# A change to a kernel

A Trainium2 kernel in raw Bass. Each change is traced through the code before it is run; then its result is given, and at the end why.

## The inputs

From the reference program:

~~~python
D_MODEL = 1024
BATCH = 1
SEQ = 256
DEPTH = 2
N_A_LAYERS = (DEPTH + 1) // 2
N_B_LAYERS = DEPTH - N_A_LAYERS
HEAD_DIM = 64
MEM_HEADS = 4
MEM_WIDTH = MEM_HEADS * HEAD_DIM
PRIMARY_WIDTH = D_MODEL - MEM_WIDTH
B_HEADS = PRIMARY_WIDTH // HEAD_DIM
CONV_CH = PRIMARY_WIDTH
CONV_WIDTH = 31
D_FF = 256 * ((8 * D_MODEL // 3 + 255) // 256)
MOBA_BLOCK = 256
MOBA_TOPK = 3
Q_CHUNK = 16
ROPE_THETA = 500000.0
ROPE_DIM = HEAD_DIM // 4
EPS = 1e-6
DEPTH_2 = 1
N_HEADS_A = 4
HEAD_DIM_A = 64
W_A = N_HEADS_A * 2 * HEAD_DIM_A
N_HEADS_B = 4
HEAD_DIM_B = D_MODEL // 8
W_B = N_HEADS_B * HEAD_DIM_B
CONV_W = 4
Q_BLOCK = 128
MLSTM_CHUNK = 64
N_IN = 4 * W_A + 5 * W_B + 2 * N_HEADS_B + 2 * D_MODEL
_drawn_inputs = setup_inputs
def setup_inputs(seed=0):
    out = dict(first_inputs(seed))
    for name, value in second_inputs(seed + 1).items():
        if name != "x":
            out[name + "_2"] = value
    return out
def setup_inputs(seed=0):
    import zlib
    import numpy as np
    out = dict(_drawn_inputs(seed))
    spreads = {}
    factors = {'ffn1_norm_g': 7.608,
     'mix_norm_g': 7.482,
     'mem_norm_g': 8.0,
     'mem_q_norm_g': 8.0,
     'mem_k_norm_g': 8.0,
     'ffn2_norm_g': 8.0,
     'a_ln_g': 48.816,
     'a_ln_b': 41.936,
     'kv_norm_g': 35.354,
     'k_norm_g': 35.449,
     'b_q_norm_g': 40.296,
     'norm_a_2': 197.76,
     'a_dw_bias': 8.0,
     'norm_pre_2': 8.0,
     'norm_post_2': 64.0,
     'b_if_2': 8.0,
     'conv_qk_2': 56.433,
     'lambda_qk_2': 8.0,
     'norm_b_2': 64.0,
     'w_a_2': 2.699,
     'w_b_2': 6.522}
    for name, (base, spread) in spreads.items():
        noise = np.random.default_rng([zlib.crc32(name.encode()), seed]).standard_normal(out[name].shape)
        drawn = base * np.exp(spread * noise) if base else spread * noise
        out[name] = __import__('jax').numpy.asarray(drawn.astype(out[name].dtype))
    for name, factor in factors.items():
        out[name] = (out[name] * factor).astype(out[name].dtype)
    return out
~~~

## The kernel

This version passes the check below. Parts that the changes do not touch are left out, as marked.

~~~python
from contextlib import ExitStack
import concourse.bass as bass
import numpy as np
from concourse import mybir
F32 = mybir.dt.float32
F32R = mybir.dt.float32r
BF16 = mybir.dt.bfloat16
I32 = mybir.dt.int32
ALU = mybir.AluOpType
ACT = mybir.ActivationFunctionType
AX = mybir.AxisListType.X
D = 1024
S = 256
# ... lines 14 to 24 left out
KLIN, QLIN, VLIN, WO1 = 234, 242, 250, 258
# ... lines 26 to 37 left out
def wide(ap, axis, n):
    v = ap.unsqueeze(axis)
    shape = list(v.shape)
    shape[axis] = n
    return v.broadcast_to(shape)
# ... lines 43 to 46 left out
def in_pairs(ap):
    return ap.rearrange("p (a b) -> p a b", a=2)
def in_heads(ap, d=64):
    return ap.rearrange("p (h d) -> p h d", d=d)
# ... lines 51 to 74 left out
    def now(self, event):
        assert self.events[self.n] == event, (self.events[self.n], event)
        self.n += 1
        return self.sem, self.by
    def at(self, event):
        return self.sem, self.value[event]
class Steps:
    def __init__(self, sem):
        self.sem, self.n = sem, 0
    def tick(self):
        self.n += 1
        return self.sem, 1
    def last(self):
# ... lines 88 to 90 left out
def weight_plan():
# ... lines 92 to 114 left out
    wo, wkv, mkv = [("w_o", l) for l in range(2)], ("w_kv", None), [("w_mem_kv", l) for l in range(2)]
# ... lines 116 to 151 left out
def buffers(nc, ctx):
    B = Space()
    def sb(name, shape, dt=F32, c=ctx):
        return c.enter_context(nc.sbuf_tensor(name, shape, dt))
    B.psum = ctx.enter_context(nc.psum_tensor("psum", [128, 8, 512], F32))
    B.bank = [B.psum[:, i, :] for i in range(8)]
    B.raw = sb("raw", [128, RAW, SLOT])
    B.whi = sb("whi", [128, SPLIT, SLOT + BESIDE], F32R)
    B.wlo = sb("wlo", [128, SPLIT, SLOT + BESIDE], F32R)
    B.acc = sb("acc", [128, 512])
    B.sqb = sb("sqb", [128, 2, 512])
    B.rowr = sb("rowr", [128, 2, S])
    B.identb = sb("identb", [128, 128], BF16)
# ... lines 165 to 168 left out
    B.maskb = sb("maskb", [128, 128], BF16)
    B.ident4 = sb("ident4", [128, 32])
    B.mhalf = sb("mhalf", [128, 16])
    x1, r1 = activations(1)
    B.x = [x0, x1]
    B.xh, B.xl = ([x[:, :, e, :] for x in (x0, x1)] for e in range(2))
    B.rh, B.rl = ([x[:, :, e, :] for x in (r0, r1)] for e in range(2))
    B.first = sb("first", [128, 80 + 8 * S])
    B.gcol = B.first[:, 0:80].rearrange("p (k g) -> p k g", k=8)
    B.hT = B.first[:, 80:80 + 8 * S].rearrange("p (k n) -> p k n", k=8)
    B.ident = sb("ident", [128, 128])
    B.ones = sb("ones", [128, 128])
    B.upper = sb("upper", [128, 128])
    B.alib = sb("alib", [128, 2, 4, S], BF16)
    B.hg = sb("hg", [128, 6, 64])
    B.small = sb("small", [128, 320])
    B.kTm = [sb(f"kTm{i}", [128, 2, S]) for i in range(2)]
    B.mkv2 = sb("mkv2", [128, 2, 2, 512])
    B.mkv = [B.mkv2[:, 0], B.mkv2[:, 1]]
    B.htmp = sb("htmp", [128, 2, 512])
# ... lines 189 to 199 left out
    mm = ExitStack()
    B.mem = sb("memt", [128, 8, S], F32, mm)
    B.memr = B.mkv2[:].rearrange("p l t n -> p l (t n)")
# ... lines 203 to 205 left out
    mx = ExitStack()
# ... lines 207 to 219 left out
    A.pbuf = [flat(B.htmp[:]), flat(A.sg[:])]
    A.ptbuf = [flat(A.gr[:]), flat(B.htmp[:])]
    mx.close()
    F1 = ffn_space(1)
    M = B.b = Space()
    kv = ExitStack()
    M.kT = sb("kT", [128, 6, S], F32, kv)
    M.vn = sb("vn", [128, 2, 768], F32, kv)
    M.cs = sb("cs", [128, 2, 2, 8], F32, kv)
    M.posi = sb("posi", [128, 2, 1], I32, kv)
    M.posf = sb("posf", [128, 2], F32, kv)
    M.freq = sb("freq", [128, 8], F32, kv)
    M.ang = sb("ang", [128, 2, 2, 8], F32, kv)
    M.rd = sb("rd", [128, 2, 2, 8], F32, kv)
    sb("even", [128, 20], F32, kv)
    F2 = ffn_space(2)
    mx = ExitStack()
    M.kn = sb("kn", [128, 2, 768], F32, mx)
    M.qn = sb("qn", [128, 2, D], F32, mx)
    M.rtmp = sb("rtmp1", [128, 2, 4, 96], F32, mx)
# ... lines 240 to 246 stand in the diff
    F3 = ffn_space(3)
    B.ffn = [F0, F1, F2, F3]
    T = B.t = Space()
    mx = ExitStack()
# ... lines 251 to 263 left out
    T.pbuf = sb("pb2", [128, 3, 512], F32, mx)
    T.ptbuf = sb("pt2", [128, 2, 256], F32, mx)
# ... lines 266 to 273 left out
def signals(nc, ctx):
    s = Space()
    def sig(name, events, by=1):
        return Signal(ctx.enter_context(nc.semaphore(name)), events, by)
    def steps(name):
        return Steps(ctx.enter_context(nc.semaphore(name)))
    T2 = range(2)
# ... lines 281 to 283 left out
    jobs = [("a", i) for i in range(2)] + [("b", i) for i in range(8)]
# ... lines 285 to 298 left out
    s.consts = sig("consts", ["ones", "ident", "upper", "identb", "mask", "half", "alib", "ident4"])
    s.fills = sig("fills", ["hc", "freq", "qk"])
    s.rstd = sig("rstd", [("n", 0), ("mem", 0), ("mem", 1), ("k0", 0), ("k0", 1), ("n", 1), ("qm", 0),
                          ("qm", 1), "ln", ("n", 2), ("k1", 0), ("k1", 1), ("n", 3), ("n", 4), ("kn", 0), ("kn", 1),
                          ("q", 0), ("q", 1), ("n", 5), ("n", 6), "ya", ("yb", 0), ("yb", 1),
                          ("out", 0), ("out", 1)])
# ... lines 305 to 311 stand in the diff
    s.pe_c = sig("pe_mix_c", ["gt", "F"] + [("xrow", t, j) for t in T2 for j in T2])
    s.zo0 = sig("zo_first_tile", range(3))
    s.att_s = sig("att_scores", jobs + jobs2)
    s.att_t = sig("att_turned", jobs + jobs2)
    s.att_v = sig("att_values", jobs + jobs2)
    s.tail = sig("out_sums", [(t, j) for t in T2 for j in T2])
    s.hi = sig("w_hi", range(SLOTS))
    s.hi0 = sig("first_hi", ["half"])
    gens = [("f0", c) for c in range(8)]
    gens += [(g, c) for g in ("mem0", "mem1") for c in range(8)]
    gens += [("m0", c) for c in range(8)]
    gens += [("o0", t, 0) for t in T2] + [("o0", c) for c in LN_ORDER]
# ... lines 324 to 335 stand in the diff
    s.g_hi = sig("ffn_hi", ffn_pairs)
    s.msq = sig("mem_squares", T2)
    s.a_sig = sig("conv_gate", range(3))
    s.cv_act = sig("conv_pe_out", CONV_PE)
    s.qm = sig("qm_rows", T2)
    s.kv = sig("mem_kv_rows", [(l, t) for l in T2 for t in T2])
    s.kT0 = sig("kT_mem", [(l, t) for l in T2 for t in T2])
    s.qT0 = sig("qT_mem", ["all"])
    s.mem_p = sig("mem_p", jobs[0:2])
# ... lines 345 to 351 left out
    s.rows_act = sig("rows_act", [("kn", 0), ("kn", 1), ("vn", 0), ("vn", 1)])
# ... lines 353 to 380 left out
                               ("q", 0), ("q", 1)])
    s.head = sig("heads", [("k0", 0), ("k0", 1), ("qm", 0), ("qm", 1), ("k1", 0), ("k1", 1), ("kn", 0), ("kn", 1),
                           ("qn", 0), ("qn", 1)])
    s.mx = sig("att_max", jobs + jobs2)
# ... lines 385 to 390 stand in the diff
    s.ln_v = sig("ln_var", ["all"])
    s.ln_mul = sig("ln_mul", LN_ORDER)
    s.ang = sig("rotary_angle", ["all"])
    s.rows_dve = sig("rows_dve", [(g, t) for t in T2 for g in ("q1", "q0")] + [("vn", 0), ("vn", 1)])
# ... lines 395 to 405 left out
    s.dve_step = steps("dve_step")
# ... lines 407 to 411 left out
def tensor_engine(nc, B, s):
    pe = nc.tensor
    bank, psum, rh, rl, ident, ones = B.bank, B.psum, B.rh, B.rl, B.ident, B.ones
    xh, xl = B.xh + B.rh[0:1], B.xl + B.rl[0:1]
    MA, MB, MC = B.a, B.b, B.t
    def mm(o, l, r, start, stop):
        return pe.matmul(o, l, r, start=start, stop=stop, skip_group_check=True)
# ... lines 419 to 423 left out
        for n, (at, b) in enumerate(NORM):
# ... lines 425 to 451 left out
    def part(x, slot, b, ks, start, stop, gen=None):
# ... lines 453 to 479 left out
    def pair(xi, k0, slot, b, ks, start, stop, gen=None):
# ... lines 481 to 493 left out
    def cols(x, K, slot, b, gen=None):
        for i, k0 in enumerate(range(0, K, 4)):
            part(x, slot + i, b, range(k0, min(K, k0 + 4)), k0 == 0, k0 + 4 >= K, gen)
    def first_use(sig, gen, c):
        if gen == "ffn":
            return
        if gen == "o0":
            if c < 6:
                pe.wait_ge(*sig.at((gen, c)))
# ... lines 503 to 510 stand in the diff
        elif gen == "mg":
            if c % 2 == 0:
                pe.wait_ge(*sig.at((gen, c // 2)))
        else:
            pe.wait_ge(*sig.at((gen, c)))
    def rows_steps(x, gen, K, slot, n, banks, tail=0, first=None, free=None):
# ... lines 517 to 544 left out
        for _ in rows_steps(*a, **k):
# ... lines 546 to 550 left out
        for tt in range(2):
# ... lines 552 to 560 left out
    def turn(src, n, gen, tt, ready, banks):
        pe.wait_ge(*ready)
        for i, c in enumerate(range(0, n, 4)):
# ... lines 564 to 566 left out
            t.then_inc(*s.pe_T.now((gen, tt, i)))
# ... lines 568 to 651 left out
        for tt in range(2):
# ... lines 653 to 674 left out
    def mix_a():
# ... lines 676 to 714 left out
        pe.wait_ge(*s.x_lo.at(("o0", 0, 0)))
        pe.wait_ge(*s.ln_sum.at("all"))
        for tt in range(2):
# ... lines 718 to 722 left out
        for _ in gm:
# ... lines 724 to 734 left out
        for tt in range(2):
# ... lines 736 to 740 left out
    def mem_turn(i):
# ... lines 742 to 749 left out
        t.then_inc(*s.att_t.now(("a", i)))
# ... lines 751 to 759 left out
    def pair_scores(i):
        b = 4 * (i % 2)
        if i >= 2:
            pe.wait_ge(*s.exp.at(("b", i - 2)))
        kw = (128 if i < 6 else S, S)
        for tt in (1, 0):
            for h in range(2):
                q = slice(64 * h, 64 * h + 64)
                k = MB.kT[q, i, 0:kw[tt]] if i < 6 else B.kTm[1][q, i - 6, :]
                t = mm(bank[b + h][:, (1 - tt) * S:(1 - tt) * S + kw[tt]], MB.qT[q, i, tt * 128:(tt + 1) * 128], k,
                       tt == 1, i >= 6)
        if i < 6:
            for h in range(2):
                for c in (128, S):
                    t = mm(bank[b + h][:, c:c + 128], B.identb[:], B.maskb[:], False, True)
        t.then_inc(*s.att_s.now(("b", i)))
    def pair_turn(i):
        if i >= 1:
# ... lines 778 to 803 stand in the diff
        pe.wait_ge(*s.h.at((4, 1)))
        rows(X1, None, 8, KLIN, 768, [[2, 3], [6, 7]])
        pe.wait_ge(*s.h.at((4, 3)))
        pe.wait_ge(*s.nv.at(4))
        gq = rows_steps(X0, "q", 8, QLIN, D, [[0, 1], [4, 5]])
        for _ in range(7):
            next(gq)
        for tt in range(2):
            pe.wait_ge(*s.rows_act.at(("kn", tt)))
# ... lines 813 to 818 left out
        for _ in gq:
            pass
        pe.wait_ge(*s.kTb.at((1, 1)))
        gv = rows_steps(X1, None, 8, VLIN, 768, [[2, 3], [6, 7]])
        for tt in range(2):
            for _ in range((3, 1)[tt]):
                next(gv)
            pe.wait_ge(*s.head.at(("qn", tt)))
            pe.wait_ge(*s.hsq.at(("q1", tt)))
            for i in range(2):
                for j in range(4):
                    t = pe.transpose(bank[4 * tt + i][:, j * 128:(j + 1) * 128],
                                     MB.qn[:, tt, (4 * i + j) * 128:(4 * i + j + 1) * 128], ident[:])
                t.then_inc(*s.pe_b.now(("qT", tt, i)))
        next(gv)
        x = B.x[1]
        pe.wait_ge(*s.qTb.at((1, 0)))
# ... lines 836 to 873 stand in the diff
        pe.wait_ge(*s.h.at((6, 3)))
        pe.wait_ge(*s.hi.at(i))
        for k in range(8):
            t = direct(bank[5][:, 0:S], h[:, k, :], l[:, k, :], 2, k, k == 0, k == 7, i if k == 0 else None)
# ... lines 878 to 880 left out
        for tt in range(2):
            t = pe.transpose(bank[5][:, tt * 8:(tt + 1) * 8], MC.oa[0:8, 0, tt * 128:(tt + 1) * 128], ident[0:8, 0:8])
        t.then_inc(*s.pe_c.now("gt"))
    def decay_sums():
# ... lines 885 to 887 left out
        mm(bank[0][:, 4:8], B.upper[:], MC.gates[:, 1, 8:12], False, True).then_inc(*s.pe_c.now("F"))
# ... lines 889 to 906 left out
    def weights_turn2(st, i):
        nk = i // 4 + 1
# ... lines 909 to 913 left out
        t.then_inc(*s.att_t.now((st, i)))
    def values2(st, i, v):
        nk = i // 4 + 1
        if i:
            pe.wait_ge(*s.att.at((st, i - 1)))
# ... lines 919 to 923 left out
    def diff_scores(i):
        tt, h = i // 4, i % 4
        kw = 128 * (tt + 1)
# ... lines 927 to 936 left out
    def mlstm_scores(i):
        tt, h = i // 4, i % 4
        kw = 128 * (tt + 1)
# ... lines 940 to 950 left out
        mm(bank[b][:, 2 * kw - 128:2 * kw], B.identb[:], B.maskb[:], False, True).then_inc(*s.att_s.now(("m", i)))
    def second():
# ... lines 953 to 994 left out
        for _ in range(3):
# ... lines 996 to 1025 left out
        for c in range(4):
# ... lines 1027 to 1030 left out
            elif c == 2:
                pe.wait_ge(*s.att.at(("m", 7)))
# ... lines 1033 to 1036 left out
    def y_turn(g, tt):
        if (g, tt) != ("ya", 0):
            before = {("ya", 1): ("ya", 0, 0), ("yb", 0): ("ya", 1, 0), ("yb", 1): ("yb", 0, 0)}[(g, tt)]
            pe.wait_ge(*s.x_hi.at(before))
            pe.wait_ge(*s.x_lo.at(before))
# ... lines 1042 to 1052 left out
        for tt in range(2):
# ... lines 1054 to 1076 left out
def scalar_engine(nc, B, A, s):
    act = nc.scalar
    bank, psum, xh, rh, hT, gcol, small = B.bank, B.psum, B.xh, B.rh, B.hT, B.gcol, B.small
    MA, MB, MC = B.a, B.b, B.t
    plan = weight_plan()
    splits = [0]
    def split_to(upto):
        while splits[0] <= min(upto, SLOTS - 1):
# ... lines 1085 to 1089 left out
            act.copy(held(hi_slot(B, i), *n), held(B.raw[:, i % RAW, :], *n)).then_inc(*s.hi.now(i))
            splits[0] += 1
    def use(slot, cap=SLOTS):
        side(slot)
        split_to(min(slot + AHEAD, cap))
    def side(slot):
        for n, (at, b) in enumerate(NORM):
# ... lines 1097 to 1125 left out
    def norm_row(n, b):
        act.wait_ge(*s.pe_norm.at((n, "row")))
        act.copy(B.rowr[:, (n + 1) % 2, :], bank[b][:, 128:384]).then_inc(*s.row.now(n))
# ... lines 1129 to 1149 left out
        for gen, gi, x in targets:
# ... lines 1151 to 1155 left out
    def turned(gen, tt, n, x, d0, banks):
        for i, c in enumerate(range(0, n, 4)):
            m = min(4, n - c)
            act.wait_ge(*s.pe_T.at((gen, tt, i)))
# ... lines 1160 to 1162 left out
    def mem_keys_turned(l, tt, b):
        act.wait_ge(*s.pe_a.at(("kT" if l == 0 else "kT1", tt)))
        act.copy(B.kTm[l][:, :, tt * 128:(tt + 1) * 128], bank[b][:, 0:256].rearrange("p (k n) -> p k n", k=2)).then_inc(
            *s.kT0.now((l, tt)))
    def start():
# ... lines 1168 to 1173 left out
        act.copy(h[:, 0:512], B.raw[:, 0, 0:512]).then_inc(*s.hi0.now("half"))
        act.copy(h[:, 512:1024], B.raw[:, 0, 512:1024]).then_inc(*s.hi.now(0))
# ... lines 1176 to 1194 left out
        for tt in range(2):
# ... lines 1196 to 1204 left out
    def ffn(f, targets):
# ... lines 1206 to 1211 left out
        def up_rounded(p):
            act.wait_ge(*s.mul.at((f, p)))
            act.copy(F.gh[:, 2 * p:2 * p + 2, :], in_pairs(F.pr[:, p % 2, :])).then_inc(*s.g_hi.now((f, p)))
# ... lines 1215 to 1245 left out
    def mix_a():
# ... lines 1247 to 1284 left out
        for c in LN_ORDER:
            act.wait_ge(*s.ln_mul.at(c))
            act.activation(MA.cv[:, c, :], MA.cv[:, c, :], ACT.Silu, bias=MA.taps[:, c, 34:35],
                           scale=MA.taps[:, c, 33:34]).then_inc(*s.act_step.tick())
            act.wait_ge(*s.act_step.last())
            act.copy(xh[0][:, c, :], MA.cv[:, c, :]).then_inc(*s.x_hi.now(("o0", c)))
# ... lines 1291 to 1302 left out
        for tt in range(2):
# ... lines 1304 to 1309 left out
    def mem_rows(l, slot, b):
        act.wait_ge(*s.used.at(slot))
        for tt in range(2):
            act.wait_ge(*s.rstd.at(("mem", tt)))
            act.activation(B.mkv[l][:, tt, :], bank[b + tt], ACT.Copy, scale=small[:, 313 + 2 * tt:314 + 2 * tt]).then_inc(
                *s.kv.now((l, tt)))
    def mem_key_squares(l, tt, sq):
        act.wait_ge(*s.kv.at((l, tt)))
        act.activation(in_heads(sq[:, tt, 0:256]), in_heads(B.mkv[l][:, tt, 0:256]), ACT.Square).then_inc(
# ... lines 1319 to 1335 left out
    def mem_turned(i):
        act.wait_ge(*s.att_t.at(("a", i)))
        act.copy(MA.ptbuf[i][:, 0:512], bank[2 * i]).then_inc(*s.pt_act.now(("a", i)))
    def mem_out(i):
        act.wait_ge(*s.att_v.at(("a", i)))
        act.copy(xh[0][:, 6 + i, :], bank[(5, 0)[i]][:, 0:S]).then_inc(*s.x_hi.now(("o0", i, 0)))
    def pair_exp(i):
# ... lines 1343 to 1356 stand in the diff
    def pair_turned(i):
        n = 256 if i < 6 else 512
        act.wait_ge(*s.att_t.at(("b", i)))
# ... lines 1360 to 1369 stand in the diff
        act.wait_ge(*s.used.at(KLIN + 7))
        act.wait_ge(*s.rstd.at(("n", 3)))
        for tt in range(2):
            c = small[:, 2 + tt:3 + tt]
            act.activation(MB.kn[:, tt, 0:512], bank[2 + 4 * tt], ACT.Copy, scale=c)
            act.activation(MB.kn[:, tt, 512:768], bank[3 + 4 * tt][:, 0:256], ACT.Copy, scale=c).then_inc(
                *s.rows_act.now(("kn", tt)))
        use(QLIN)
        for tt in range(2):
            act.wait_ge(*s.rows_act.at(("kn", tt)))
            act.activation(in_heads(MB.sq[:, tt, 0:768]), in_heads(MB.kn[:, tt, :]), ACT.Square).then_inc(
# ... lines 1381 to 1384 left out
        for tt in range(2):
# ... lines 1386 to 1393 left out
        for tt in range(2):
            for e in range(2):
                if e:
                    act.wait_ge(*s.rows_dve.at(("q1", tt)))
# ... lines 1398 to 1402 left out
        use(VLIN + 2)
        for tt, i in ((0, 0), (0, 1), (1, 0)):
            act.wait_ge(*s.pe_b.at(("qT", tt, i)))
            act.copy(MB.qT[:, 4 * i:4 * i + 4, tt * 128:(tt + 1) * 128],
                     bank[4 * tt + i].rearrange("p (k n) -> p k n", k=4)).then_inc(*s.qTb.now((tt, i)))
        for k in (3, 4, 5):
            use(VLIN + k)
# ... lines 1410 to 1431 stand in the diff
            prep(5, p, [("f3", 6, xh[0])])
    def tap0(c):
        act.wait_ge(*s.qk.at(c))
        for b in (2 * c, 2 * c + 1):
# ... lines 1436 to 1452 left out
    def y_squares(k, j):
        act.wait_ge(*s.att.at(("d" if k == "a" else "m", j)))
# ... lines 1455 to 1460 left out
    def pT_copy(st, i):
        nk = i // 4 + 1
        act.wait_ge(*s.att_t.at((st, i)))
        if i >= 2:
            act.wait_ge(*s.att_v.at((st, i - 2)))
        act.copy(MC.ptbuf[:, i % 2, 0:nk * 128], bank[4][:, 0:nk * 128]).then_inc(*s.pt_act.now((st, i)))
# ... lines 1467 to 1472 left out
    def second():
        act.wait_ge(*s.used.at(QK2 - 1))
        act.dma_start(MC.ctap[:], A["short_taps"]).then_inc(*s.ld_ctap.now("all"))
        act.dma_start(MC.ptbuf[:, 0, :], rows128(A["lambda_qk_2"].rearrange("a b d -> (a b d)"))).then_inc(
# ... lines 1477 to 1505 left out
        for i in range(10):
            if i < 8:
                kw = 128 * (i // 4 + 1)
# ... lines 1509 to 1512 left out
                if i >= 3:
                    act.wait_ge(*s.att_t.at(("d", i - 3)))
# ... lines 1515 to 1523 left out
        act.wait_ge(*s.att.at(("d", 7)))
# ... lines 1525 to 1553 left out
        act.wait_ge(*s.y.at(("ya", 1)))
# ... lines 1555 to 1563 left out
        for c in range(4):
            use(WB2 + c)
            act.wait_ge(*s.u.at(("sum", c)))
            act.copy(rh[0][:, 2 * c:2 * c + 2, :], MC.ga[:, 2 * c:2 * c + 2, :]).then_inc(*s.x_hi.now(("mg", c)))
        for k in range(8):
            use(OUT2 + k)
        for tt in range(2):
# ... lines 1571 to 1577 left out
    def gate_fns():
# ... lines 1579 to 1581 left out
        act.activation(e2, e1, ACT.Exp).then_inc(*s.act_step.tick())
        act.wait_ge(*s.act_step.last())
        act.activation(e2, e2, ACT.Ln, bias=1.0).then_inc(*s.c_act.now("ln"))
    def row_back(tt, j, b):
        act.wait_ge(*s.pe_c.at(("xrow", tt, j)))
        act.copy(MC.xrow[tt][:, j * 512:(j + 1) * 512], bank[b]).then_inc(*s.xrow.now((tt, j)))
# ... lines 1588 to 1591 left out
    def mlstm(i):
        kw = 128 * (i // 4 + 1)
# ... lines 1594 to 1597 left out
        if i >= 3:
            act.wait_ge(*s.att_t.at(("m", i - 3)))
        act.activation(p[:, 1, :], bank[i % 3][:, kw:2 * kw], ACT.Exp, bias=nM).then_inc(*s.exp.now(("m", i)))
# ... lines 1601 to 1610 left out
def vector_engine(nc, B, s):
    dve = nc.vector
    bank, psum, xh, xl, rh, rl, hT, gcol, small = B.bank, B.psum, B.xh, B.xl, B.rh, B.rl, B.hT, B.gcol, B.small
    MA, MB, MC = B.a, B.b, B.t
    plan = weight_plan()
    splits = [0]
    def split_to(upto):
        while splits[0] <= min(upto, SLOTS - 1):
# ... lines 1619 to 1621 left out
            dve.tensor_tensor(held(lo_slot(B, i), *n), held(B.raw[:, i % RAW, :], *n),
                              held(hi_slot(B, i), *n).bitcast(F32), ALU.subtract).then_inc(*s.lo.now(i))
            splits[0] += 1
    def use(slot, cap=SLOTS):
        side(slot)
        split_to(min(slot + AHEAD, cap))
    def side(slot):
        for n, (at, b) in enumerate(NORM):
# ... lines 1630 to 1676 left out
        for gen, gi, (h, l) in targets:
# ... lines 1678 to 1801 left out
    def conv_steps():
        for c in CONV_DVE:
            for k in range(31):
# ... lines 1805 to 1809 left out
                else:
                    dve.wait_ge(*s.dve_step.last())
# ... lines 1812 to 1816 left out
                else:
                    t.then_inc(*s.dve_step.tick())
                yield
    def some(steps, n):
        for _ in range(n):
            next(steps, None)
    def mix_a():
        cd = conv_steps()
        row = wide(row_of(1), 1, 2)
        def a_rows(p):
# ... lines 1827 to 1831 left out
            dve.tensor_tensor(in_pairs(B.htmp[:, p % 2, :]), in_pairs(bank[(0, 1, 0)[p]]), row, ALU.mult).then_inc(
                *s.a_a.now(p))
        def gate_rows(p):
# ... lines 1835 to 1837 left out
            dve.tensor_tensor(in_pairs(MA.gr[:, p % 2, :]), in_pairs(bank[(2, 3, 4)[p]]), row, ALU.mult).then_inc(
                *s.a_r.now(p))
        def conv_in(p):
            dve.wait_ge(*s.a_sig.at(p))
            dve.wait_ge(*s.a_a.at(p))
            dve.tensor_tensor(MA.hc[:, 2 * p:2 * p + 2, 30:30 + S], in_pairs(MA.sg[:, p % 2, :]),
                              in_pairs(B.htmp[:, p % 2, :]), ALU.mult).then_inc(*s.hc.now(p))
# ... lines 1845 to 1904 left out
        dve.tensor_tensor(part, MA.cv[:, 3, :], MA.cv[:, 4, :], ALU.add).then_inc(*s.dve_step.tick())
        dve.wait_ge(*s.dve_step.last())
# ... lines 1907 to 1910 left out
        for c in range(6):
# ... lines 1912 to 1915 left out
            dve.tensor_tensor(MA.cv[:, c, :], MA.cv[:, c, :], bank[4][:, 0:S], ALU.subtract).then_inc(*s.ln_sub.now(c))
        dve.wait_ge(*s.ln_sq.at(5))
        dve.tensor_tensor(MA.hc[:, 0:3, 0:S], MA.hc[:, 0:3, 0:S], MA.hc[:, 3:6, 0:S], ALU.add).then_inc(*s.dve_step.tick())
        for c in (1, 2):
            dve.wait_ge(*s.dve_step.last())
# ... lines 1921 to 1928 left out
        for i, c in enumerate(LN_ORDER):
# ... lines 1930 to 1933 left out
            dve.wait_ge(*s.x_hi.at(("o0", c)))
            dve.tensor_tensor(xl[0][:, c, :], MA.cv[:, c, :], xh[0][:, c, :].bitcast(F32), ALU.subtract).then_inc(
# ... lines 1936 to 1942 left out
    def mem_max(i):
# ... lines 1944 to 1947 left out
        dve.wait_ge(*s.dve_step.last())
        dve.tensor_scalar(small[:, c + 4:c + 8], small[:, c:c + 4], -0.125, None, ALU.mult).then_inc(*s.mx.now(("a", i)))
    def mem_weights():
        dve.wait_ge(*s.rsum.at(("a", 1)))
        p = MA.pbuf[1][:, 2 * S:4 * S].rearrange("p (q n) -> p q n", q=2)
        dve.tensor_tensor(p, p, wide(small[:, 190:192], 2, S), ALU.mult).then_inc(*s.mem_pd.now("half"))
    def mem_sums(i):
        c = 160 + 16 * i
        dve.wait_ge(*s.exp.at(("a", i)))
        dve.reciprocal(small[:, c + 12:c + 16], small[:, c + 8:c + 12]).then_inc(*s.rsum.now(("a", i)))
    def mem_turned(i):
        dve.wait_ge(*s.att_t.at(("a", i)))
        dve.tensor_copy(MA.ptbuf[i][:, 512:1024], bank[2 * i + 1]).then_inc(*s.pt_dve.now(("a", i)))
    def mem_out(i):
        dve.wait_ge(*s.x_hi.at(("o0", i, 0)))
        dve.tensor_tensor(xl[0][:, 6 + i, :], bank[(5, 0)[i]][:, 0:S], xh[0][:, 6 + i, :].bitcast(F32), ALU.subtract).then_inc(
            *s.x_lo.now(("o0", i, 0)))
    def rotary():
        dve.wait_ge(*s.ld_pos.at("all"))
        dve.tensor_copy(MB.posf[:], MB.posi[:, :, 0]).then_inc(*s.dve_step.tick())
        dve.wait_ge(*s.fills.at("freq"))
        dve.wait_ge(*s.dve_step.last())
        for tt in range(2):
            t = dve.tensor_scalar(MB.ang[:, tt, 1, :], MB.freq[:], MB.posf[:, tt:tt + 1], None, ALU.mult)
        t.then_inc(*s.dve_step.tick())
# ... lines 1973 to 1978 left out
        dve.wait_ge(*s.dve_step.last())
        dve.tensor_scalar(k1, a1, float(1 / (2 * np.pi)), magic, ALU.mult, ALU.add).then_inc(*s.dve_step.tick())
        dve.wait_ge(*s.dve_step.last())
        dve.tensor_scalar(k1, k1, -magic, None, ALU.add).then_inc(*s.dve_step.tick())
        for c in (c1, c2, c3):
            dve.wait_ge(*s.dve_step.last())
            dve.scalar_tensor_tensor(out=a1, in0=k1, scalar=-c, in1=a1, op0=ALU.mult, op1=ALU.add).then_inc(
                *s.dve_step.tick())
        dve.wait_ge(*s.dve_step.last())
        dve.tensor_scalar(a0, a1, float(np.pi / 2), None, ALU.add).then_inc(*s.dve_step.tick())
        dve.wait_ge(*s.dve_step.last())
        dve.tensor_scalar(k0, a0, float(np.pi), None, ALU.is_gt).then_inc(*s.dve_step.tick())
        dve.wait_ge(*s.dve_step.last())
        dve.scalar_tensor_tensor(out=a0, in0=k0, scalar=-float(2 * np.pi), in1=a0, op0=ALU.mult, op1=ALU.add).then_inc(
            *s.dve_step.tick())
        dve.wait_ge(*s.dve_step.last())
        dve.tensor_scalar(MB.ang[:], MB.ang[:], 3.1415925, -3.1415925, ALU.min, ALU.max).then_inc(*s.ang.now("all"))
    def rope(key, x, tt, nh):
# ... lines 1997 to 2000 left out
        dve.wait_ge(*s.dve_step.last())
        for o, a, b in ((m[0], x1, co), (m[1], x2, si), (m[2], x2, co), (m[3], x1, si)):
            t = dve.tensor_tensor(o, a, b, ALU.mult)
        t.then_inc(*s.dve_step.tick())
        dve.wait_ge(*s.dve_step.last())
        dve.tensor_tensor(x1, m[0], m[1], ALU.subtract)
        dve.tensor_tensor(x2, m[2], m[3], ALU.add).then_inc(*s.head.now(key))
    def pair_max(i):
        b = 4 * (i % 2)
        c = 160 + 16 * (i % 4)
        dve.wait_ge(*s.att_s.at(("b", i)))
        for tt in (1, 0):
            kw = 128 * (tt + 1) if i < 6 else S
            t = dve.reduce_max(small[:, c + 2 * tt:c + 2 * tt + 2], psum[:, b:b + 2, (1 - tt) * S:(1 - tt) * S + kw], AX)
        t.then_inc(*s.dve_step.tick())
        if i == 0:
            dve.wait_ge(*s.rstd.at(("q", 1)))
        r = small[:, 48:176].rearrange("p (t n) -> p t n", t=2)[:, :, 2 * i:2 * i + 2]
# ... lines 2019 to 2045 stand in the diff
            q = slice(256 * e, 256 * (e + 1))
            t = dve.scalar_tensor_tensor(out=in_heads(MB.qn[:, tt, 512 + 256 * e:768 + 256 * e]),
                                         in0=in_heads(bank[4 * tt + 1][:, q]), scalar=r, in1=wide(B.hg[:, 4 + e, :], 1, 4),
                                         op0=ALU.mult, op1=ALU.mult)
        t.then_inc(*s.rows_dve.now(("q1", tt)))
        dve.wait_ge(*s.hsq.at(("q0", tt)))
        dve.scalar_tensor_tensor(out=in_heads(MB.qn[:, tt, 0:512]), in0=in_heads(bank[4 * tt]), scalar=r,
                                 in1=wide(B.hg[:, 4, :], 1, 8), op0=ALU.mult, op1=ALU.mult).then_inc(
# ... lines 2054 to 2056 left out
    def mix_b():
# ... lines 2058 to 2060 left out
        for tt in range(2):
# ... lines 2062 to 2065 left out
        for tt in range(2):
# ... lines 2067 to 2074 left out
        for tt in range(2):
            query_rows(tt)
            dve.wait_ge(*s.rows_dve.at(("q0", tt)))
            rope(("qn", tt), MB.qn[:, tt, 0:768], tt, 12)
            use(VLIN + tt)
        use(VLIN + 2)
        dve.wait_ge(*s.pe_b.at(("qT", 1, 1)))
        dve.tensor_copy(MB.qT[:, 4:8, 128:256], bank[5].rearrange("p (k n) -> p k n", k=4)).then_inc(*s.qTd.now((1, 1)))
        use(VLIN + 3)
        use(VLIN + 4)
# ... lines 2085 to 2112 stand in the diff
            add_h(5, p, WO1 + (2, 3, 5, 7)[p], (0, 2, 6, 4)[p], [("f3", 6, (xh[0], xl[0]))])
    def conv4():
        for c2 in range(0, 8, 2):
            at = {}
            for k in range(1, 4):
                for c in (c2, c2 + 1):
# ... lines 2119 to 2126 left out
                    else:
                        t.then_inc(*s.dve_step.tick())
# ... lines 2129 to 2149 left out
    def diff_max(i):
        kw = 128 * (i // 4 + 1)
# ... lines 2152 to 2154 left out
        dve.tensor_reduce(small[:, c0:c0 + 2], psum[:, b:b + 2, 0:kw], AX, ALU.max, negate=True).then_inc(
            *s.mx.now(("d", i)))
    def diff(i):
        kw = 128 * (i // 4 + 1)
# ... lines 2159 to 2162 left out
        dve.reciprocal(rc, sums).then_inc(*s.dve_step.tick())
        dve.wait_ge(*s.dve_step.last())
        dve.scalar_tensor_tensor(out=r, in0=sums[:, 0:1], scalar=MC.lam[:, 5:6], in1=rc[:, 1:2], op0=ALU.mult,
                                 op1=ALU.mult).then_inc(*s.dve_step.tick())
        dve.wait_ge(*s.dve_step.last())
        dve.scalar_tensor_tensor(out=p[:, 0, :], in0=p[:, 1, :], scalar=r, in1=p[:, 0, :], op0=ALU.mult,
                                 op1=ALU.add).then_inc(*s.p.now(("d", i)))
    def mlstm(i):
        tt, h = i // 4, i % 4
        kw = 128 * (tt + 1)
        b = i % 3
        col = 160 + 12 * (i % 3)
        M, nM, e, den = (small[:, col + q:col + q + 1] for q in range(4))
        p = MC.pbuf[:, i % 3, 0:2 * kw].rearrange("p (c k) -> p c k", c=2)
        dve.wait_ge(*s.att_s.at(("m", i)))
        dve.tensor_reduce(M, bank[b][:, kw:2 * kw], AX, ALU.max, negate=True).then_inc(*s.dve_step.tick())
        dve.wait_ge(*s.dve_step.last())
        dve.tensor_scalar(nM, M, 0.0, None, ALU.min).then_inc(*s.mx.now(("m", i)))
        dve.wait_ge(*s.mx.at(("m", i)))
        dve.tensor_tensor(e, nM, MC.gates[:, tt, 12 + h:13 + h], ALU.subtract).then_inc(*s.floor.now(i))
# ... lines 2183 to 2187 left out
        dve.tensor_reduce(small[:, col + 4:col + 5], small[:, col + 2:col + 4], AX, ALU.max,
                          apply_absolute_value=True).then_inc(*s.dve_step.tick())
        dve.wait_ge(*s.dve_step.last())
        dve.reciprocal(small[:, col + 5:col + 6], small[:, col + 4:col + 5]).then_inc(*s.dve_step.tick())
    def z_gain(i, norm):
# ... lines 2193 to 2195 left out
        dve.tensor_tensor(z, z, wide(MC.nab[:, norm, :], 1, 2), ALU.mult).then_inc(*s.c_dve.now(("zz", i)))
# ... lines 2197 to 2207 left out
    def second():
        cg = conv4()
        row2 = wide(row_of(6), 1, 2)
        def keys(c):
            dve.wait_ge(*s.used.at(QK2 + (2, 3, 5, 7)[c]))
            dve.tensor_tensor(MC.qk[:, 2 * c:2 * c + 2, 3:3 + S], in_pairs(bank[(2, 3, 0, 1)[c]]), row2, ALU.mult).then_inc(
# ... lines 2214 to 2241 left out
        dve.tensor_tensor(l12, l12, MC.lamr[:, 1:4:2, :], ALU.mult).then_inc(*s.dve_step.tick())
        dve.wait_ge(*s.dve_step.last())
# ... lines 2244 to 2247 left out
        for c in range(4):
            for i in range(2):
                use(AQK2 + 2 * c + i)
                some(cg, 2)
                if c == 0 and i == 1:
                    dve.wait_ge(*s.pe_c.at("gt"))
                    dve.tensor_tensor(MC.gt[:], in_pairs(bank[5][:, 0:16]), wide(MC.bif[:], 1, 2), ALU.add).then_inc(
# ... lines 2255 to 2258 left out
            if c == 2:
                dve.wait_ge(*s.c_act.at("ln"))
                dve.scalar_tensor_tensor(out=lf, in0=fg, scalar=0.0, in1=e2, op0=ALU.min, op1=ALU.subtract).then_inc(
# ... lines 2262 to 2264 left out
        dve.tensor_tensor(MC.lam[:, 4:5], MC.lam[:, 3:4], MC.lam[:, 2:3], ALU.subtract).then_inc(*s.dve_step.tick())
        dve.wait_ge(*s.dve_step.last())
# ... lines 2267 to 2275 left out
        dve.tensor_copy(Fc, in_pairs(bank[0][:, 0:8])).then_inc(*s.c_dve.now("F"))
        dve.wait_ge(*s.c_dve.at("F"))
        dve.tensor_tensor(w, MC.gt[:, :, 0:4], Fc, ALU.subtract).then_inc(*s.c_dve.now("w"))
# ... lines 2279 to 2285 left out
        for i in range(10):
# ... lines 2287 to 2289 left out
            if 0 <= j < 8:
                c0 = 160 + 12 * (j % 3)
                dve.wait_ge(*s.att_v.at(("d", j)))
                dve.tensor_scalar(MC.oa[:, j // 4, (j % 4) * 128:(j % 4 + 1) * 128], bank[5][:, 0:128],
                                  small[:, c0 + 6:c0 + 7], None, ALU.mult).then_inc(*s.att.now(("d", j)))
# ... lines 2295 to 2297 left out
        for _ in range(3):
# ... lines 2299 to 2334 left out
        for c in range(4):
# ... lines 2336 to 2343 left out
            dve.wait_ge(*s.x_hi.at(("mg", c)))
            dve.tensor_tensor(rl[0][:, 2 * c:2 * c + 2, :], in_pairs(ga), rh[0][:, 2 * c:2 * c + 2, :].bitcast(F32),
                              ALU.subtract).then_inc(
# ... lines 2347 to 2352 left out
        for tt in range(2):
# ... lines 2354 to 2372 left out
def gpsimd_engine(nc, B, s):
    pool = nc.gpsimd
    MA, MB, MC, small = B.a, B.b, B.t, B.small
    def step(t):
        t.then_inc(*s.pool_step.tick())
        pool.wait_ge(*s.pool_step.last())
    def constants():
        pool.memset(B.ones[:], 1.0).then_inc(*s.consts.now("ones"))
        step(pool.memset(B.ident[:], 0.0))
        pool.affine_select(out=B.ident[:], in_=B.ident[:], compare_op=ALU.not_equal, fill=1.0, base=0,
                           pattern=[[-1, 128]], channel_multiplier=1).then_inc(*s.consts.now("ident"))
# ... lines 2384 to 2386 left out
        pool.wait_ge(*s.consts.at("ident"))
        pool.tensor_copy(B.identb[:], B.ident[:]).then_inc(*s.consts.now("identb"))
# ... lines 2389 to 2394 left out
        for tt in range(2):
# ... lines 2396 to 2425 left out
    for tt in range(2):
        pool.wait_ge(*s.msq.at(tt))
        rstd(("mem", tt), small[:, 312 + 2 * tt:313 + 2 * tt], small[:, 313 + 2 * tt:314 + 2 * tt], D, 1)
    for tt in range(2):
# ... lines 2430 to 2437 left out
    for tt in range(2):
# ... lines 2439 to 2442 left out
    for tt in range(2):
# ... lines 2444 to 2450 left out
    for tt in range(2):
        heads(("kn", tt), 12, 32 + 64 * tt)
    for tt in range(2):
        ss, r = small[:, 32 + 64 * tt:48 + 64 * tt], small[:, 48 + 64 * tt:64 + 64 * tt]
# ... lines 2455 to 2460 stand in the diff
    norm(6)
    g2 = (1.0 - LAM_INIT) ** 2
    pool.wait_ge(*s.ysq.at(("a", 7)))
    step(pool.tensor_scalar(small[:, 208:216], small[:, 200:208], 1.0 / (128 * g2), EPS / g2, ALU.mult, ALU.add))
    pool.tensor_tensor(small[:, 208:216], small[:, 208:216], B.mhalf[:, 0:8], ALU.pow).then_inc(*s.rstd.now("ya"))
    for tt in range(2):
        pool.wait_ge(*s.ysq.at(("b", 4 * tt + 3)))
        rstd(("yb", tt), small[:, 216 + 4 * tt:220 + 4 * tt], small[:, 224 + 4 * tt:228 + 4 * tt], 128, 4)
    for tt in range(2):
# ... lines 2470 to 2475 left out
def sync_engine(nc, B, A, s):
    sp = nc.sync
    MA = B.a
    def conv_loads():
        sp.wait_ge(*s.x_lo.at(("mem1", 7)))
# ... lines 2481 to 2498 left out
    for j, (_, _, nk, _, n) in enumerate(weight_plan()):
# ... lines 2500 to 2509 left out
    for tt in range(2):
# ... lines 2511 to 2517 left out
        B = buffers(nc, ctx)
        B.out = out
        B.conv_mem = nc.dram_tensor("conv_mem", (3, 2, 128, 32 + S), F32, kind="Internal").ap()
# ... lines 2521 to 2541 left out
    for i, ((name, l), k0, nk, c0, n) in enumerate(weight_plan()):
# ... lines 2543 to 2565 left out
~~~

## The check

Each version is built for the chip and then run in the instruction-level simulator with its race detector on. The run must end, and the outputs must be finite and agree with the reference within bounds. A version can fail by a data race, a semaphore race, a deadlock, NaN or inf, wrong values, a read of memory that it has not written, or a refusal by the build. The simulator fills memory that was never written with NaN and refuses most reads of bytes that still belong to an earlier tile.

## Change 1, to the kernel above

~~~diff
--- before.py
+++ after.py
@@ -240,7 +240,9 @@
     M.qT = sb("qT", [128, 8, S], F32, mx)
     M.att = sb("att1", [128, 2, D], F32, mx)
     M.sq = M.att
-    M.pbuf = [M.qn[:, 0, :], M.qn[:, 1, :], sb("pb1", [128, D], F32, mx)]
+    M.pbuf = [M.qn[:, 0, :], M.qn[:, 1, :], sb("pb1", [128, D], F32, mx), M.att[:, 0, :]]
+    M.rwide = M.rtmp[:].rearrange("p t a b -> p (t a b)").rearrange("p (b n) -> p b n", n=S)
+    M.obuf = M.att[:, 1, :].rearrange("p (b n) -> p b n", b=4)
     M.ptbuf = [flat(M.kn[:])[:, 0:D], sb("pt1", [128, D], F32, mx)]
     mx.close()
     kv.close()
@@ -305,7 +307,7 @@
     s.pool_step = steps("pool_step")
     s.used = sig("slot_used", range(OUT2 + 4))
     s.pe_norm = sig("pe_norm", [(n, w) for n in range(7) for w in ("stat", "row") if w == "stat" or n in NORM_ROWS])
-    s.pe_T = sig("pe_T", [("o1", t, i) for i in T2 for t in T2] + [(g, t, 0) for g in ("ya", "yb") for t in T2])
+    s.pe_T = sig("pe_T", [(g, t, 0) for g in ("ya", "yb") for t in T2])
     s.pe_a = sig("pe_mix_a", [("kT", 0), ("kT", 1), "qT", "mean", "var", "row", ("kT1", 0), ("kT1", 1)])
     s.pe_conv = sig("pe_conv", CONV_PE)
     s.pe_b = sig("pe_mix_b", [("kT", t, i) for t in T2 for i in T2] + [("qT", t, i) for t in T2 for i in T2])
@@ -324,12 +326,13 @@
     gens += [("f1", c) for c in range(8)]
     gens += [(g, 2 * p + j) for p in P4 for g in ("kv", "f2") for j in T2]
     gens += [("q", c) for c in range(8)]
-    gens += [("o1", t, i) for i in T2 for t in T2]
     gens += [(g, c) for g in ("f3", "w2") for c in range(8)]
     gens += [(g, t, 0) for g in ("ya", "yb") for t in T2]
     gens += [("mg", c) for c in range(4)]
     s.x_hi = sig("x_hi", gens)
     s.x_lo = sig("x_lo", gens)
+    s.recip_wide = sig("att_recip_wide", range(8))
+    s.o_hi, s.o_lo = sig("att_hi", range(8)), sig("att_lo", range(8))
     s.row = sig("norm_row", NORM_ROWS)
     s.sq = sig("squares", h_pairs)
     s.silu = sig("ffn_silu", ffn_pairs)
@@ -385,6 +388,8 @@
     s.pt_dve = sig("att_pT_dve", jobs)
     s.p = sig("att_p", jobs2)
     s.rsum = sig("mem_sums", jobs[0:2])
+    s.recip_row = sig("att_recip_row", range(8))
+    s.recip = sig("att_recip", jobs[2:])
     s.att = sig("att_out", jobs[2:] + jobs2)
     s.ln_sub = sig("ln_sub", range(6))
     s.ln_sum = sig("ln_sum", ["all"])
@@ -503,8 +508,7 @@
             elif c == 6:
                 pe.wait_ge(*sig.at((gen, 1, 0)))
         elif gen == "o1":
-            if c % 4 == 0:
-                pe.wait_ge(*sig.at((gen, 1, c // 4)))
+            pe.wait_ge(*(s.o_hi if sig is s.x_hi else s.o_lo).at(c))
         elif gen in ("ya", "yb"):
             if c % 4 == 0:
                 pe.wait_ge(*sig.at((gen, 1, 0)))
@@ -778,26 +782,29 @@
             pe.wait_ge(*s.pt_dve.at(("b", i - 1)))
             pe.wait_ge(*s.pt_act.at(("b", i - 1)))
         pe.wait_ge(*s.exp.at(("b", i)))
-        for j in range(6 if i < 6 else 8):
-            t = pe.transpose(bank[2 + 4 * (j // 4)][:, j % 4 * 128:(j % 4 + 1) * 128],
-                             MB.pbuf[i % 3][:, j * 128:(j + 1) * 128], ident[:])
+        for d, j in enumerate((4, 0, 1, 5, 2, 3) if i < 6 else (4, 0, 5, 1, 6, 2, 7, 3)):
+            pe.transpose(bank[2 + 4 * (d // 4)][:, d % 4 * 128:(d % 4 + 1) * 128],
+                         MB.pbuf[i % 4][:, j * 128:(j + 1) * 128], ident[:])
+        pe.wait_ge(*s.recip_wide.at(i))
+        if i >= 2:
+            pe.wait_ge(*s.att.at(("b", i - 2)))
+        for tt in range(2):
+            t = pe.transpose(bank[3 + 4 * (i % 2)][:, 256 + tt * 128:384 + tt * 128],
+                             MB.rwide[:, i % 3, tt * 128:(tt + 1) * 128], ident[:])
         t.then_inc(*s.att_t.now(("b", i)))
     def pair_values(i):
-        if i >= 2:
-            pe.wait_ge(*s.att.at(("b", i - 2)))
         pe.wait_ge(*s.pt_dve.at(("b", i)))
         pe.wait_ge(*s.pt_act.at(("b", i)))
-        for tt in (1, 0):
-            nk = tt + 1 if i < 6 else 2
+        n = 384 if i < 6 else 512
+        for k in range(2):
+            q0 = 128 if k and i < 6 else 0
             for h in range(2):
-                for k in range(nk):
-                    if i < 6:
-                        v = MB.vn[:, k, (2 * i + h) * 64:(2 * i + h + 1) * 64]
-                    else:
-                        v = B.mkv[1][:, k, 256 + (2 * i - 12 + h) * 64:256 + (2 * i - 11 + h) * 64]
-                    j = 4 * (1 - tt) + h * nk + k
-                    t = mm(bank[3 + 4 * (i % 2)][:, tt * 128 + h * 64:tt * 128 + (h + 1) * 64],
-                           MB.ptbuf[i % 2][:, j * 128:(j + 1) * 128], v, k == 0, k == nk - 1)
+                if i < 6:
+                    v = MB.vn[:, k, (2 * i + h) * 64:(2 * i + h + 1) * 64]
+                else:
+                    v = B.mkv[1][:, k, 256 + (2 * i - 12 + h) * 64:256 + (2 * i - 11 + h) * 64]
+                t = mm(bank[3 + 4 * (i % 2)][64 * h:64 * h + 64, q0:S], v,
+                       MB.ptbuf[i % 2][:, h * n + k * S:h * n + k * S + S - q0], k == 0, k == 1)
         t.then_inc(*s.att_v.now(("b", i)))
     def mix_b():
         X0, X1 = (rh[0], rl[0]), (rh[1], rl[1])
@@ -836,38 +843,28 @@
         pair_scores(0)
         pe.wait_ge(*s.qTd.at((1, 1)))
         pair_scores(1)
+        for _ in range(2):
+            next(gv)
+        pair_scores(2)
         for _ in gv:
             pass
-        for i in range(2, 12):
-            if i in (4, 6):
-                if i == 4:
-                    pe.wait_ge(*s.rows_dve.at(("vn", 1)))
-                pair_values(i - 4)
-            if i < 8:
-                pair_scores(i)
-            if i == 2:
-                pe.wait_ge(*s.rows_act.at(("vn", 1)))
-            if i >= 4 and i not in (4, 6):
-                pair_values(i - 4)
-            if i < 10:
-                pair_turn(i - 2)
-            if i == 9:
-                for tt in range(2):
-                    att_turn(tt, 0, tt, 3)
+        pair_scores(3)
+        pe.wait_ge(*s.rows_act.at(("vn", 1)))
+        pe.wait_ge(*s.rows_dve.at(("vn", 1)))
+        for i in range(8):
+            pair_turn(i)
+            if i < 4:
+                pair_scores(i + 4)
+            if i != 3:
+                pair_values(i if i < 3 else i - 1)
         pair(1, 0, WO1, 0, range(4), True, False, "o1")
-        for tt in range(2):
-            att_turn(tt, 1, 4 + tt, 7)
+        pair_values(7)
         pair(1, 0, WO1 + 1, 2, range(4), True, False)
         pair(1, 0, WO1 + 2, 0, range(4, 8), False, True, "o1")
         pair(1, 0, WO1 + 3, 2, range(4, 8), False, True)
         for c, b in ((4, 6), (6, 4)):
             for e in range(2):
                 pair(1, 0, WO1 + c + e, b, range(4 * e, 4 * e + 4), e == 0, e == 1)
-    def att_turn(tt, i, b, last):
-        pe.wait_ge(*s.att.at(("b", last)))
-        for c in range(4 * i, 4 * i + 4):
-            t = pe.transpose(bank[b][:, c % 4 * 128:(c % 4 + 1) * 128], MB.att[:, tt, c * 128:(c + 1) * 128], ident[:])
-        t.then_inc(*s.pe_T.now(("o1", tt, i)))
     def gate_cols():
         i = GATE2
         h, l = weights(i, 8, 128)
@@ -1343,14 +1340,14 @@
         b = 4 * (i % 2)
         c = 160 + 16 * (i % 4)
         act.wait_ge(*s.mx.at(("b", i)))
-        if i >= 3:
-            act.wait_ge(*s.att_t.at(("b", i - 3)))
+        if i >= 4:
+            act.wait_ge(*s.att_t.at(("b", i - 4)))
         for tt in (1, 0):
             kw = 128 * (tt + 1) if i < 6 else S
             for h in range(2):
                 q = 2 * tt + h
                 r = 48 + 64 * tt + 2 * i + h
-                t = act.activation(MB.pbuf[i % 3][:, 512 * (1 - tt) + h * kw:512 * (1 - tt) + (h + 1) * kw],
+                t = act.activation(MB.pbuf[i % 4][:, 512 * (1 - tt) + h * kw:512 * (1 - tt) + (h + 1) * kw],
                                    bank[b + h][:, (1 - tt) * S:(1 - tt) * S + kw], ACT.Exp, bias=small[:, c + 4 + q:c + 5 + q],
                                    scale=small[:, r:r + 1], accum_out=small[:, c + 8 + q:c + 9 + q])
         t.then_inc(*s.exp.now(("b", i)))
@@ -1360,10 +1357,6 @@
         if i >= 2:
             act.wait_ge(*s.att_v.at(("b", i - 2)))
         act.copy(MB.ptbuf[i % 2][:, 512:512 + n], bank[6][:, 0:n]).then_inc(*s.pt_act.now(("b", i)))
-    def att_turned(tt, i, b):
-        act.wait_ge(*s.pe_T.at(("o1", tt, i)))
-        act.copy(xh[1][:, 4 * i:4 * i + 4, tt * 128:(tt + 1) * 128],
-                 bank[b].rearrange("p (k n) -> p k n", k=4)).then_inc(*s.x_hi.now(("o1", tt, i)))
     def mix_b():
         for i in range(8):
             use(KLIN + i)
@@ -1410,22 +1403,19 @@
         pair_exp(0)
         pair_exp(1)
         use(VLIN + 6)
+        pair_exp(2)
         act.wait_ge(*s.used.at(VLIN + 7))
         for tt in range(2):
             act.activation(MB.vn[:, tt, 0:512], bank[2 + 4 * tt], ACT.Copy, scale=small[:, 2 + tt:3 + tt]).then_inc(
                 *s.rows_act.now(("vn", tt)))
-        for i in range(2, 10):
-            pair_turned(i - 2)
-            if i == 4:
+        for i in range(8):
+            pair_turned(i)
+            if i < 5:
+                pair_exp(i + 3)
+            elif i == 5:
                 use(VLIN + 7)
-            if i < 8:
-                pair_exp(i)
-        for tt in range(2):
-            att_turned(tt, 0, tt)
-        use(WO1)
-        for tt in range(2):
-            att_turned(tt, 1, 4 + tt)
-        use(WO1 + 1)
+        for i in range(2):
+            use(WO1 + i)
         for p in range(4):
             for i in range((1, 1, 2, 2)[p]):
                 use(WO1 + (2, 3, 4, 6)[p] + i)
@@ -2019,27 +2009,26 @@
         dve.wait_ge(*s.dve_step.last())
         dve.scalar_tensor_tensor(out=in_pairs(small[:, c + 4:c + 8]), in0=in_pairs(small[:, c:c + 4]), scalar=-1.0, in1=r,
                                  op0=ALU.mult, op1=ALU.mult).then_inc(*s.mx.now(("b", i)))
-    def pair_turned(i):
+    def pair_recip(i):
         c = 160 + 16 * (i % 4)
         dve.wait_ge(*s.exp.at(("b", i)))
         if i >= 4:
-            dve.wait_ge(*s.att.at(("b", i - 4)))
-        dve.reciprocal(small[:, c + 12:c + 16], small[:, c + 8:c + 12]).then_inc(*s.dve_step.tick())
+            dve.wait_ge(*s.recip_wide.at(i - 4))
+        dve.reciprocal(small[:, c + 12:c + 16], small[:, c + 8:c + 12]).then_inc(*s.recip.now(("b", i)))
+    def pair_turned(i):
         dve.wait_ge(*s.att_t.at(("b", i)))
         if i >= 2:
             dve.wait_ge(*s.att_v.at(("b", i - 2)))
         dve.tensor_copy(MB.ptbuf[i % 2][:, 0:512], bank[2]).then_inc(*s.pt_dve.now(("b", i)))
+        if i >= 4:
+            dve.wait_ge(*s.o_lo.at(i - 4))
+        dve.tensor_copy(MB.obuf[:, i % 4, :], bank[3 + 4 * (i % 2)][:, S:2 * S]).then_inc(*s.recip_row.now(i))
     def pair_out(i):
-        c = 160 + 16 * (i % 4)
+        b = bank[3 + 4 * (i % 2)]
         dve.wait_ge(*s.att_v.at(("b", i)))
-        dve.tensor_tensor(MB.att[:, :, i * 128:(i + 1) * 128].rearrange("p t (h d) -> p t h d", h=2),
-                          bank[3 + 4 * (i % 2)][:, 0:256].rearrange("p (t h d) -> p t h d", t=2, h=2),
-                          wide(in_pairs(small[:, c + 12:c + 16]), 3, 64), ALU.mult).then_inc(*s.att.now(("b", i)))
-    def att_turned(tt, i, b):
-        o = (slice(None), slice(4 * i, 4 * i + 4), slice(tt * 128, (tt + 1) * 128))
-        dve.wait_ge(*s.x_hi.at(("o1", tt, i)))
-        dve.tensor_tensor(xl[1][o], bank[b].rearrange("p (k n) -> p k n", k=4), xh[1][o].bitcast(F32),
-                          ALU.subtract).then_inc(*s.x_lo.now(("o1", tt, i)))
+        dve.wait_ge(*s.recip_row.at(i))
+        o = MB.obuf[:, i % 4, :]
+        dve.tensor_tensor(o, b[:, 0:S], o, ALU.mult).then_inc(*s.att.now(("b", i)))
     def query_rows(tt):
         r = small[:, 6 + tt:7 + tt]
         for e in range(2):
@@ -2085,28 +2074,27 @@
         pair_max(0)
         pair_max(1)
         use(VLIN + 5)
+        pair_recip(0)
+        pair_recip(1)
+        pair_max(2)
         dve.wait_ge(*s.used.at(VLIN + 7))
         for tt in range(2):
             dve.tensor_scalar(MB.vn[:, tt, 512:768], bank[3 + 4 * tt][:, 0:256], small[:, 2 + tt:3 + tt], None,
                               ALU.mult).then_inc(*s.rows_dve.now(("vn", tt)))
-        for i in range(2, 10):
-            if i < 8:
-                pair_max(i)
-            if i == 3:
-                use(VLIN + 6)
-            if i == 6:
-                use(VLIN + 7)
-            pair_turned(i - 2)
-            if i >= 4:
-                pair_out(i - 4)
-        for tt in range(2):
-            att_turned(tt, 0, tt)
-        pair_out(6)
+        pair_max(3)
+        for i in range(8):
+            pair_turned(i)
+            if i < 4:
+                pair_max(i + 4)
+            if i:
+                pair_out(i - 1)
+            if i < 6:
+                pair_recip(i + 2)
+            if i in (3, 5):
+                use(VLIN + 6 + (i - 3) // 2)
         pair_out(7)
-        use(WO1)
-        for tt in range(2):
-            att_turned(tt, 1, 4 + tt)
-        use(WO1 + 1)
+        for i in range(2):
+            use(WO1 + i)
         for p in range(4):
             for i in range((1, 1, 2, 2)[p]):
                 use(WO1 + (2, 3, 4, 6)[p] + i)
@@ -2455,6 +2443,22 @@
         pool.wait_ge(*s.ssum.at(("q", tt)))
         step(pool.tensor_scalar(r, ss, 64 * EPS, None, ALU.add))
         pool.tensor_tensor(r, r, B.mhalf[:, 0:16], ALU.pow).then_inc(*s.rstd.now(("q", tt)))
+    def recip_wide(i):
+        pool.wait_ge(*s.recip.at(("b", i)))
+        if i >= 3:
+            pool.wait_ge(*s.att_t.at(("b", i - 3)))
+        c = 172 + 16 * (i % 4)
+        pool.tensor_copy(in_heads(MB.rwide[:, i % 3, :]), wide(small[:, c:c + 4], 2, 64)).then_inc(*s.recip_wide.now(i))
+    recip_wide(0)
+    recip_wide(1)
+    for i in range(8):
+        if i < 6:
+            recip_wide(i + 2)
+        o, h = MB.obuf[:, i % 4, :], B.xh[1][:, i, :]
+        pool.wait_ge(*s.att.at(("b", i)))
+        pool.tensor_copy(h, o).then_inc(*s.o_hi.now(i))
+        pool.wait_ge(*s.o_hi.at(i))
+        pool.tensor_tensor(B.xl[1][:, i, :], o, h.bitcast(F32), ALU.subtract).then_inc(*s.o_lo.now(i))
     norm(5)
     pool.wait_ge(*s.used.at(QK2 - 1))
     pool.memset(MC.qk[:, :, 0:3], 0.0).then_inc(*s.fills.now("qk"))
~~~

### Trace

1. The hunks, in order.
 - buffers: `M.pbuf` gains `M.att[:, 0, :]`. `M.rwide` views `rtmp` as [128,3,256] (2·4·96 = 768). `M.obuf` views `M.att[:, 1, :]` as [128,4,256].
 - signals: the "o1" events leave `pe_T`, `x_hi` and `x_lo`. `recip_wide`, `o_hi`, `o_lo`, `recip_row` and `recip` are added.
 - PE `first_use`: "o1" waits per chunk on `o_hi`/`o_lo`.
 - PE `pair_turn`: new block order into banks 2 and 6, plus two transposes of `rwide` into bank 3 or 7, columns 256:512.
 - PE `pair_values`: `v` becomes the stationary operand, and the output is feature-major in bank 3 or 7, columns 0:256.
 - PE `mix_b`: new order; `att_turn` is gone.
 - ACT: four probability buffers, `att_turned` gone, new order.
 - DVE: `pair_recip`; `pair_turned` also copies the upper half of bank 3/7 to `obuf`; `pair_out` multiplies in place.
 - Pool: `recip_wide(i)`, then the hi/lo split of each pair.

2. Block order, pairs 0 to 5. `pair_exp` writes tt=1 at 0 (h0: blocks 0,1; h1: blocks 2,3) and tt=0 at 512 (blocks 4,5). Order (4,0,1,5,2,3) puts h0 in columns 0:384 as (tt0,k0), (tt1,k0), (tt1,k1), and h1 in 384:768 likewise. `h * n + k * S` with n=384 reads 0 with 256 columns, then 256 with 128 columns for queries 128:256. For h1 it reads 384 and 640. These match.

3. Pairs 6 and 7. tt=0 now holds blocks 4,5 (h0) and 6,7 (h1). Order (4,0,5,1,6,2,7,3) gives h0: tt0k0, tt1k0, tt0k1, tt1k1. With n=512 the reads are 0, 256, 512 and 768. The copies cover 0:512 from bank 2 and 512:512+n from bank 6, so every column read was written.

4. Does the reciprocal land on the right partition? `c = 172 + 16 * (i % 4)` is the c+12 column, ordered 2·tt+h. Widened by 64, columns 0:128 of `rwide` hold tt=0 (h0, then h1). Transposed, partition 64h+d and column 256+tt·128+query hold 1/sum. The values go to partitions `64 * h:64 * h + 64`, columns tt·128+query. Both layouts agree.

5. Could the `start` of h=1 clear h=0's bits? The Trainium skill's PSUM page gives the zero region as the bank times the quadrants written. h=0 covers quadrants 0 and 1, h=1 covers 2 and 3. Clearing leaves data alone, so the reciprocals in columns 256:512 survive as values. For k=1 only columns 128:256 accumulate, with bits set by k=0. The sums are right.

6. The new scratch memory. `rwide` is first written after `recip.at(("b", 0))`, which follows `exp` 0, hence the scores and the q rotation that used `rtmp`. Reuse at i≥3 waits for `att_t` of i-3. `obuf[i % 4]` at i≥4 waits for `o_lo.at(i - 4)`. `pbuf[3]` overlays `sq`, whose sums precede `rstd` of q. `pbuf[i % 4]` reuse waits for `att_t` i-4. These close.

7. Does the new order deadlock? PE turn 0 needs exp 0 and `recip_wide` 0; DVE gives recip 0 and 1 before the vn rows. Scores 4 needs exp 2, which ACT issues before its vn copies. In a middle trip, i=3: turn 3 needs exp 3 (ACT trip 0) and `recip_wide` 3 (Pool trip 1, from DVE recip 3 in trip 1). Turn 5 waits for att 3, and values 3 is issued after turn 4. Last: turn 7 waits for att 5, values 5 follows turn 6, and `pair_out(5)` is in DVE trip 6. Pool trip i waits for att i after publishing `recip_wide` i+2. No cycle appears among the printed lines.

8. `small` reuse. `pair_recip(i)` at i≥4 waits for `recip_wide.at(i - 4)`, so columns c+12:c+16 are read before reuse. exp 4 overwrites c+8:c+12 only after mx 4, and recip 0 precedes that on DVE with completed steps between them. This is safe.

9. Bank 3/7 at the start of a turn. The transposes of `rwide` wait for `att.at(("b", i - 2))`, and `pair_out(i - 2)` waited for `recip_row` i-2. Both DVE readers of that bank have finished. For i=0 and 1, `rows_dve.at(("vn", 1))` covers DVE's read of banks 3 and 7. The entry is guarded.

10. The same bank between turn and values. DVE in `pair_turned(i)` runs:
 `dve.tensor_copy(MB.ptbuf[i % 2][:, 0:512], bank[2]).then_inc(*s.pt_dve.now(("b", i)))`
 and then
 `dve.tensor_copy(MB.obuf[:, i % 4, :], bank[3 + 4 * (i % 2)][:, S:2 * S]).then_inc(*s.recip_row.now(i))`.
 What holds PE's `pair_values(i)` until this second copy is done? Its waits are only `pt_dve.at(("b", i))` and `pt_act.at(("b", i))`. `pt_dve` fires at the end of the first copy, just before the second begins. The only printed wait on `recip_row` is on DVE itself, in `pair_out`.

11. Run for i=0. PE finishes turn 0, issues scores 4 (banks 0 and 1), and waits for pt_dve 0 and pt_act 0. DVE completes the bank 2 copy and starts reading bank 3, columns 256:512, on all 128 partitions. PE is then free to write bank 3, columns 0:256, partitions 0:64 and 64:128. Bank and quadrants are the same and the columns disjoint. The PSUM page says a TensorE write beside a VectorE read of one bank × quadrant raises a collision even at disjoint columns, and that guarding must be by bank × quadrant.

12. Does something else order them on later trips? At i=1 PE issues scores 5 before values 1; its exp 3 does not depend on `recip_row` 1. At i=3 values 3 is delayed past turn 4. Turn 4 needs `recip_wide` 4, from recip 4, which DVE issues in trip 2, before `recip_row` 3, so that gives no order. Values 6 waits for pt_dve 6, issued before turn 7. Values 7 follows only the WO1 pair, whose o_hi and o_lo 0 to 3 come from earlier pairs. At i=7 `o_lo.at(3)` also delays DVE's read, and does not hold PE behind it. No trip is closed.

13. Is the overlap merely theoretical? For i=0, exp 2 is issued before the vn rows, so scores 4 need not hold PE long, and the DVE read begins straight after the increment that releases PE. The 512-column DVE copy is longer than ACT's 256-column one, so `pt_dve` tends to be the last release. The kernel elsewhere separates engines by bank (ACT on bank 6, DVE on bank 2).

14. The tail. WO1 uses bank 0 (exp 6 done), bank 2 (pt_dve 7 awaited by values 7), and banks 6 and 4. Per-chunk `o_hi`/`o_lo` waits cover `xh[1]` and `xl[1]`. Pool touches only SBUF, as it must. Nothing further appears.

15. Weighing. The layout arithmetic, slot reuse and progress hold. The unordered pair is the DVE read of the reciprocal half of bank 3/7 against PE's value matmuls into the other half, first at pair 0. The forecast is a PSUM bank conflict, reported as a data race before any values are compared.

Verdict before the run: it fails with a data race (chance of passing: 14 in 100).

### Result

The version failed with a data race.

~~~text
PsumBankConflict: PSUM bank conflict (core 0): PE WRITE(psum) and the earlier DVE READ(psum) both use PSUM bank 3, partitions 0-31, and nothing orders them: the earlier instruction is DVE instruction #645 and engine PE is only synchronized with DVE instructions through #644.
Prior Instruction I-14238 : DVE TensorCopy out=[dt.float32@att1_set+1024:[[2048, 128], [1, 256]]] in=[dt.float32@psum_set+1792:[[4096, 128], [1, 256]]]  update:S[att_recip_row]++1
Current Instruction I-6883 :  PE Matmult wait:S[att_pT_act]>=3 out=[dt.float32@psum_set+1536:[[4096, 64], [1, 256]]] in=[dt.float32@kn_set:[[1536, 128], [1, 256]], dt.float32@vn_set:[[1536, 128], [1, 64]]] start_tensor_calc=True stop_tensor_calc=False tile_size=(128, 64) tile_position=(0, 0) 
~~~

## Trying a fix

Steps 10 and 11 found this. DVE #645 reads `psum` from 1792, bank 3 column 256; the PE write starts at 1536, column 0. `att_pT_act`>=3 marks pair 0, and DVE synchronization ends at #644. `pair_values(i)` must also wait for `recip_row` i.

~~~diff
--- before.py
+++ after.py
@@ -794,4 +794,5 @@
         t.then_inc(*s.att_t.now(("b", i)))
     def pair_values(i):
+        pe.wait_ge(*s.recip_row.at(i))
         pe.wait_ge(*s.pt_dve.at(("b", i)))
         pe.wait_ge(*s.pt_act.at(("b", i)))
~~~

Each value matmul now follows DVE's completed read of the same bank's upper half, for all eight pairs. The risk is a deadlock: `recip_row` i needs turn i, values i-2 and, from pair 4, `o_lo` i-4. PE issues that turn and those values before values i, and Pool needs only earlier `att` events, so no cycle appears. A second fault hidden in later pairs or in the left-out slot code remains possible. Chance of passing: 82 in 100.

The patched version passed the check.

The run confirms that one wait on `recip_row` orders all eight pairs and ends without deadlock in the simulator; the patched version was not run on a chip. It cures the fault and keeps the change's layout. It gives up the overlap of the `obuf` copy with the value matmuls. The `pt_dve` wait beside it now adds nothing, since `recip_row` follows it on DVE. No other printed place needs mending. The deadlock argument before the run said that Pool needs only earlier `att` events, which is not so: Pool reaches `o_lo` i-4 only after `recip_wide` i-2, which needs `recip` i-2 and, from pair 5, `att_t` i-5. DVE issues that `recip` in trip i-4 and PE that turn in trip i-5, both before `recip_row` i is needed, so there is still no cycle.

## Why change 1 failed

The deciding rule is in the Trainium skill's PSUM page and in the message: two engines must be ordered per bank and 32-partition quadrant, even for disjoint columns. Before the change DVE had no copy from the upper half of bank 3 or 7 at this point, so the waits on `pt_dve` and `pt_act`, with those on the `vn` rows and, from pair 2, on `att` i-2, were enough. If the accesses overlap on a chip, the page measures this pairing as `PSUM_COLLISION`, status 1004, and says colliding readers mostly get wrong data.

The trace in hindsight. The forecast was right, with the real cause: steps 10 and 11 found the missing wait and the exact pair, pair 0.

Step 12 is false in "No trip is closed". Turn i waits for `att` i-2. For i from 4 to 7, `pair_values(i - 1)` follows turn i, and DVE issues `pair_out(i - 2)` in trip i-1, after `pair_turned(i - 1)`. So values 3, 4, 5 and 6 are ordered behind their `recip_row` copies by DVE's queue order. Among the printed waits values 0, 1, 2 and 7 stay open. The step looked at `recip_wide` 4 and missed `att` 2.

Step 5 is false in "For k=1 only columns 128:256 accumulate": `q0` is 128 only for pairs 0 to 5. For pairs 6 and 7 the k=1 matmuls accumulate over columns 0:256, whose bits k=0 has set, so the sums are still right.

Step 13's claim about which copy releases PE is an estimate; the message settles only that nothing orders the two accesses. The patched version's pass supports the layout, reuse and progress steps under the simulator.

To carry over. When a change adds a second read of a PSUM bank after the copy whose semaphore releases the matmuls, check that the matmuls into any column of that bank, in the 32-partition quadrants that are read, are ordered against the new read as well, by a wait of their own or through other waits.
